# A change to a kernel

A Trainium2 kernel in raw Bass. Each change is traced through the code before it is run; then its result is given, and at the end why.

## The inputs

From the reference program:

~~~python
D_MODEL = 2048
BATCH = 1
SEQ = 256
DEPTH = 2
N_A = DEPTH // 2
N_B = DEPTH - N_A
EXPAND = 2
D_INNER = EXPAND * D_MODEL
SSM_HEAD_DIM = 64
N_SSM_HEADS = D_INNER // SSM_HEAD_DIM
D_STATE = 128
N_GROUPS = 8
HEADS_PER_GROUP = N_SSM_HEADS // N_GROUPS
CONV_W = 4
CONV_DIM = D_INNER + 2 * N_GROUPS * D_STATE
IN_DIM = D_INNER + CONV_DIM + N_SSM_HEADS
CHUNK = 128
DIFF_HEAD_DIM = 64
N_DIFF_HEADS = D_MODEL // (2 * DIFF_HEAD_DIM)
Q_BLOCK = 128
NUM_BUCKETS = 32
MAX_DISTANCE = 128
D_FF = 4 * D_MODEL
NORM_EPS = 1e-6
kernel_name = "yoco_mamba2_diffattn_block"
~~~

The reference program's inputs, by name, type and shape:

~~~text
x: float32 [1, 256, 2048]
a_in_proj: float32 [1, 2048, 10304]
a_conv_w: float32 [1, 4, 6144]
a_conv_b: float32 [1, 6144]
a_dt_bias: float32 [1, 64]
a_A_log: float32 [1, 64]
a_D: float32 [1, 64]
a_gate_norm_w: float32 [1, 4096]
a_out_proj: float32 [1, 4096, 2048]
kv_norm_w: float32 [2048]
w_k: float32 [2048, 2048]
w_v: float32 [2048, 2048]
rel_bias: float32 [32, 16]
b_w_q: float32 [1, 2048, 2048]
b_lambda_q1: float32 [1, 64]
b_lambda_k1: float32 [1, 64]
b_lambda_q2: float32 [1, 64]
b_lambda_k2: float32 [1, 64]
b_subln_w: float32 [1, 128]
b_out_proj: float32 [1, 2048, 2048]
norm_pre_mix: float32 [2, 2048]
norm_post_mix: float32 [2, 2048]
norm_pre_mlp: float32 [2, 2048]
norm_post_mlp: float32 [2, 2048]
mlp_w1: float32 [2, 2048, 8192]
mlp_w2: float32 [2, 8192, 2048]
~~~

## The kernel

This version passes the check below. Parts that the changes do not touch are left out, as marked.

~~~python
from contextlib import ExitStack
import numpy as np
import concourse.bass as bass
from concourse import mybir
F32 = mybir.dt.float32
F32R = mybir.dt.float32r
I32 = mybir.dt.int32
BF16 = mybir.dt.bfloat16
ALU = mybir.AluOpType
ACT = mybir.ActivationFunctionType
AX = mybir.AxisListType.X
P = 128
D = 2048
S = 256
MT = S // P
DI = 2 * D
G = 8
R = 8
# ... lines 19 to 27 left out
HG = 4
# ... lines 29 to 31 left out
BLK = 512
KT = D // P
NT = D // BLK
# ... lines 35 to 39 left out
LEAD = 4
SLAB = 1024
SMALL_LOADS = 9
RING = 4
UNIT = 512
X_PHASE, KV_PHASE, B_PHASE = 32, 32, (0, 0)
SLOT = SLAB + UNIT // 4
SHIFT = {"v": KV_PHASE // 4}
MLP_TURNS = ((4, 7), (5, 5), (6, 6), (7, 7), (4, 4), (5, 5), (6, 6), (7, 7))
TURN_BANKS = (((3, 3), (4, 4), (5, 5), (6, 6), (2, 2), (7, 7), (3, 3), (4, 4)), MLP_TURNS,
# ... lines 50 to 56 stand in the diff
H_PIECE = ((0, 1), (2, 2), (3, 3), (3, 3), (4, 4), (4, 4), (5, 5), (5, 5))
LAST_PARTS = ((0, 0, 512), (1, 0, 256), (1, 256, 512))
AWAKE, FIRST_AWAKE = 30, 16
H_STEPS = MT * len(H_PIECES)
Y_SUMS = MT * NT + 1
SEED_BITS, SEED_SLOPE, SEED_PLUS = 0x5F1FFFF9, 0.703952253, 2.38924456
# ... lines 63 to 82 left out
        self.raw, self.split = n % RING, n % LEAD
        self.used = number + 1
        self.arrived = 16 * (n // RING + 1)
class Phase:
    def __init__(self, slabs, blocks, before, per_block=1):
        self.slabs, self.blocks, self.per_block, self.next = slabs, blocks, per_block, None
        self.first = self.block0 = self.ready0 = 0
# ... lines 90 to 94 left out
    def slab(self, k, t=0, per=0):
        if per == 0 and k >= self.slabs:
            return self.next.slab(k - self.slabs) if self.next else None
        assert per % LEAD == 0 and per % RING == 0
        n = self.first + k
        slab = Slab(n, n + t * per)
        slab.arrived += t * (16 * per // RING)
        return slab
    def features(self, b):
        return self.ready0 + self.per_block * (b + 1)
def shift_ahead(order, k):
    return SHIFT.get(order[k + LEAD][0], 0) if k + LEAD < len(order) else 0
def above(value, floor=0):
    return not isinstance(value, int) or value > floor
def is_last(g, blocks=QG):
    return isinstance(g, int) and g == blocks - 1
class Tally:
    def __init__(self, engine, sem):
        self.engine, self.sem, self.base, self.k, self.at = engine, sem, 0, 0, 0
    def mark(self, ins):
        ins.then_inc(self.sem, 1)
        self.k += 1
    def wait(self, back=0):
        self.engine.wait_ge(self.sem, self.at + self.k - back)
# ... lines 119 to 127 left out
def piece(n):
    return slice(n * D // PIECES, (n + 1) * D // PIECES)
def build(nc, w, out):
    mix = Phase(1 + 20 + 7 * 28 + 8, G, None)
# ... lines 132 to 137 stand in the diff
        return [(n, i) for n, c in names for i in range(c)]
    MIX_FIRST = units(("xs", 5)) + units(("dt", 1)) + units(("xs", 8))[5:] + units(("bc", 4), ("z", 8))
    FIRST_TURNS = {0: (0, 1), 1: (2, 3), 2: (4,), 3: (5,), 4: (6, 7)}
    MIX_BODY = units(("xs", 8), ("bc", 4), ("acc", 8), ("z", 8))
# ... lines 142 to 144 left out
    MLP_BODY = units(("acc0", 8), ("up0", 8), ("acc1", 8), ("up1", 8))
    MLP_LAST = units(("acc0", 8), ("acc1", 8))
# ... lines 147 to 163 left out
    LAST_BANKS = {mix: (5, 6, 7), mlp0: (6, 7, 0), att: (5, 6, 7), mlp1: (6, 7, 0)}
# ... lines 165 to 167 left out
    with ctx:
        def sb(name, shape, dt=F32, stack=ctx):
            return stack.enter_context(nc.sbuf_tensor(name, shape, dt))
        rooms = {}
        def halves(name, shape, phase, stack=ctx):
            n = shape[1] * shape[2]
            room = stack.enter_context(nc.sbuf_tensor(name, [P, 2 * n + phase // 4], F32R, align_bytes=UNIT))
            rooms[name] = room
# ... lines 176 to 179 left out
        def sem(name):
            return ctx.enter_context(nc.semaphore(name))
        h = sb("h", [P, MT, D])
        y = sb("y", [P, MT, D])
        raw = sb("raw", [P, RING, SLAB])
        whi, wlo = halves("whl", [P, LEAD, SLOT], 0)
# ... lines 186 to 191 stand in the diff
        ones = sb("ones", [P, P])
        rs_row = sb("rs_row", [P, S])
        par = sb("par", [P, 4 * P])
        subw = sb("subw", [P, 1])
        diag = sb("diag", [P, MT, P])
        part = sb("part", [P, MT, NT + 1 + PIECES])
        ssy, ssh = part[:, :, 0:NT + 1], part[:, :, NT + 1:]
        stat = sb("stat", [P, 22])
        sum_y, sum_h, rsy, rsh, ssg, rsg, rsa, rs_x, rs_h, rs_a, rs_k = (
# ... lines 201 to 203 left out
        ps = ctx.enter_context(nc.psum_tensor("ps", [P, 8, BLK], F32))
# ... lines 205 to 243 left out
        bhi, blo = [b0[0], b1[0]], [b0[1], b1[1]]
# ... lines 245 to 261 left out
        cum_dram = nc.dram_tensor("cum_scratch", [NH, S], F32, kind="Internal").ap()
        bias_dram = nc.dram_tensor("bias_scratch", [HEADS, P + S], F32, kind="Internal").ap()
        raw_in = [sem(f"raw_in{i}") for i in range(RING)]
        hi_ready, lo_ready, slab_used = sem("hi_ready"), sem("lo_ready"), sem("slab_used")
# ... lines 266 to 270 left out
        postw_in, cum_out, cumb_in, bias_out, tab_in = (
            sem("postw_in"), sem("cum_out"), sem("cumb_in"), sem("bias_out"), sem("tab_in"))
        y_zeroed, acc_added, part_done, part_added = sem("y_zeroed"), sem("acc_added"), sem("part_done"), sem("part_added")
        xt_first, x_first_hi, x_first_lo = sem("xt_first"), sem("x_first_hi"), sem("x_first_lo")
        y_sq, yw_ready, h_new, h_sq, rms_ready = sem("y_sq"), sem("yw_ready"), sem("h_new"), sem("h_sq"), sem("rms_ready")
        rows_cleared = sem("rows_cleared")
        xt_done, x_hi, x_lo = sem("xt_done"), sem("x_hi"), sem("x_lo")
        b_hi, h_ready, u_ready, u_low = sem("b_hi"), sem("h_ready"), sem("u_ready"), sem("u_low")
        xk_hi, xk_lo, rs_spread, rs_row_ready = sem("xk_hi"), sem("xk_lo"), sem("rs_spread"), sem("rs_row_ready")
        dve_chain, act_chain, pool_chain = sem("dve_chain"), sem("act_chain"), sem("pool_chain")
        dt_rows = sem("dt_rows")
        dt_done, dt_v, dt_e, dt_l, da_ready, cum_done, cum_ready = (
            sem("dt_done"), sem("dt_v"), sem("dt_e"), sem("dt_l"), sem("da_ready"), sem("cum_done"), sem("cum_ready"))
        cumt_done, cumt_ready, expd_ready = sem("cumt_done"), sem("cumt_ready"), sem("expd_ready")
        cpar_ready, gcum_ready = sem("cpar_ready"), sem("gcum_ready")
        pre_ready, conv_done, silu_done = sem("pre_ready"), sem("conv_done"), sem("silu_done")
        seg_done, decay_done = sem("seg_done"), sem("decay_done")
        spread_done, xs_ready, pool_ready, cb_ready, mt_ready = (
            sem("spread_done"), sem("xs_ready"), sem("pool_ready"), sem("cb_ready"), sem("mt_ready"))
        state_done, state_ready, y_done, zs_ready = (
            sem("state_done"), sem("state_ready"), sem("y_done"), sem("zs_ready"))
        gated, g_sq, g_added, g_summed, sums_read, ecb_ready = (
            sem("gated"), sem("g_sq"), sem("g_added"), sem("g_summed"), sem("sums_read"), sem("ecb_ready"))
        q_copied, k_copied, v_copied = sem("q_copied"), sem("k_copied"), sem("v_copied")
        lg_done, lg_ready, ex_ready, at_ready, at_t, at_copied = (
            sem("lg_done"), sem("lg_ready"), sem("ex_ready"), sem("at_ready"), sem("at_t"), sem("at_copied"))
        o_done, o_sq, o_ready, ot_done = sem("o_done"), sem("o_sq"), sem("o_ready"), sem("ot_done")
# ... lines 298 to 303 stand in the diff
            def load(s, src, tiles):
                free = sp.lower_val(s.n + 1 - RING if isinstance(s.n, int) else sp.snap(s.n + 1 - RING))
                dst = raw[:, s.raw, :].rearrange("p (t n) -> p t n", t=tiles)
                dma = sp.dma_start(dst, src.rearrange("(t p) n -> p t n", p=P))
                if above(s.n, RING - 1):
                    dma.wait_op(lo_ready, free, "sem-ge")
                dma.then_inc(raw_in[s.raw], 16)
            def tile(mat, row, rows, col, cols):
                return mat[bass.ds(row, rows), bass.ds(col, cols)]
# ... lines 313 to 323 left out
            def rows(dst, lo, vec):
                n = vec.shape[0] // P
                sp.dma_start(dst[lo:lo + n, :], vec.rearrange("(r c) -> r c", c=P)).then_inc(small_in, 16)
            for n in range(PIECES):
                src = w["x"][0, :, piece(n)]
                sp.dma_start(h[:, :, piece(n)], src.rearrange("(t p) n -> p t n", p=P)).then_inc(x_in[n], 16)
# ... lines 330 to 364 left out
            mlp(mlp0, 0)
            def att_load(s, unit, i, g):
                if unit in OUT_BLOCK:
                    out_load(s, i, OUT_BLOCK[unit])
                else:
                    load(s, tile({"q": w_q, "k": w_k, "v": w_v}[unit], 256 * i, 256, g * BLK, BLK), 2)
            def out_load(s, i, b):
                load(s, tile(o_proj, b * BLK + 256 * (i % 2), 256, BLK * (i // 2), BLK), 2)
            for g in range(QG):
                for k, (unit, i) in enumerate(ATT[g]):
                    att_load(att.slab(ATT_STARTS[g] + k), unit, i, g)
# ... lines 376 to 386 stand in the diff
            chain = Tally(pool, pool_chain)
            g_ = nc.gpsimd
            g_.memset(pre[:, :, 0:TAPS - 1], 0.0)
            g_.memset(ones[:, :], 1.0)
            chain.mark(g_.memset(ident[:, :], 0.0))
            chain.mark(g_.memset(causal[:, :], 1.0))
            chain.wait()
            g_.affine_select(out=ident[:, :], in_=ident[:, :], compare_op=ALU.not_equal, fill=1.0, base=0,
# ... lines 395 to 407 left out
            for b in range(BUCKETS):
                lo, hi = P + bounds[b], P + bounds[b + 1]
                last = g_.tensor_copy(bias_row[:, lo:hi], relrow[:, b:b + 1].to_broadcast([HEADS, hi - lo]))
            chain.mark(last)
            chain.wait()
# ... lines 413 to 426 left out
            def group(g):
                if above(g):
                    pool.wait_ge(silu_done, 2 * g)
                for lo, n, at0 in ((0, 4, g * 4), (4, 1, 32 + g), (5, 1, 40 + g)):
                    for tp in range(TAPS + 1):
                        col = P * (1 + tp // 2) + 48 * (tp % 2)
# ... lines 433 to 443 left out
                src = cum_dram[bass.ds(g * R, R), :].rearrange("r s -> (r s)").partition_broadcast(P)
# ... lines 445 to 466 left out
            pool.dma_start(postw[:, :], w["norm_post_mix"][0].partition_broadcast(P)).then_inc(postw_in, 16)
# ... lines 468 to 476 left out
            def tab_load(g):
                src = bass.AP(tensor=bias_dram.tensor, offset=g * (HG * (P + S)) + 1,
                              ap=[[1, P], [P + S, HG], [1, S]])
                pool.dma_start(tab[:, :, :], src).then_inc(tab_in, 16)
# ... lines 481 to 488 left out
            zero_y(3)
        @block.scalar
        def _(act):
            chain = Tally(act, act_chain)
# ... lines 493 to 501 stand in the diff
                act.wait_ge(h_new, H_STEPS * (r - 1) + MT * (p + 3))
                if p >= 2:
                    act.wait_ge(h_sq, MT * PIECES * r + MT * (p - 1))
                for t in range(MT):
                    square_sum(MT * (p % 2) + t, h[:, t, piece(p)], ssh[:, t, p:p + 1], h_sq)
            def x_tile(r, i, j, dst, col):
                k = 2 * i + j
                return sc.activation(dst[:, k, :], ps[:, TURN_BANKS[r][i][j], j * S:(j + 1) * S], ACT.Copy,
                                     scale=par[:, col + k:col + k + 1])
            def x_half(r, i, dst, col, done):
                act.wait_ge(xt_done, KT // 2 * r + i + 1)
                x_tile(r, i, 0, dst, col)
                x_tile(r, i, 1, dst, col).then_inc(done, 1)
# ... lines 515 to 517 left out
            def xk_half(i):
                act.wait_ge(x_lo, KT + i + 1)
                x_tile(2, i, 0, khi, 64)
                x_tile(2, i, 1, khi, 64).then_inc(xk_hi, 1)
            def x_first(r, col):
                act.wait_ge(xt_first, r)
                x_tile(r, 0, 0, xhi, col).then_inc(x_first_hi, 1)
                act.wait_ge(xt_done, KT // 2 * r + 1)
                x_tile(r, 0, 1, xhi, col).then_inc(x_hi, 1)
# ... lines 527 to 529 left out
            def output_norm(ph, r, i):
                added = NT * (ph.block0 + ph.blocks - 1)
                for nt in {2: (0,), 4: (1,), 6: (2,)}.get(i, ()):
                    act.wait_ge(acc_added, added + nt + 1)
                    for t in range(MT):
                        square_sum(MT * (nt % 2) + t, y[:, t, nt * BLK:(nt + 1) * BLK], ssy[:, t, nt:nt + 1], y_sq)
                if i < 7:
                    return
                for n, (t, lo, hi) in enumerate(LAST_PARTS):
                    if n < 2:
                        act.wait_ge(part_added, 2 * r + n + 1)
                    else:
                        act.wait_ge(acc_added, added + NT)
                    sc.activation(junk[:, MT + t, lo:hi], y[:, t, (NT - 1) * BLK + lo:(NT - 1) * BLK + hi], ACT.Square,
                                  accum_out=ssy[:, t, NT - 1 + n // 2:NT + n // 2]).then_inc(y_sq, 1)
# ... lines 545 to 559 left out
            def scale_x(n):
                lo, hi = X_PIECES[n]
# ... lines 562 to 642 left out
            def steps(ph, first_k, order, body, t=0, per=0, urgent=False, early=None):
                for k, (unit, i) in enumerate(order):
                    ahead = ph.slab(first_k + k + LEAD, t, per)
                    if early:
                        early(unit, i, ph.slab(first_k + k, t, per))
                    if urgent and k >= len(order) - 2:
                        body(unit, i)
                        if ahead:
                            split(ahead, shift_ahead(order, k))
                        continue
                    if ahead:
                        split(ahead, shift_ahead(order, k))
                        act.wait_ge(hi_ready, ahead.used)
                    else:
                        act.wait_ge(slab_used, ph.slab(first_k + k).used)
                    body(unit, i)
# ... lines 659 to 663 left out
            def mlp(ph, r, col):
                x_first(r, col)
                h_squares(r, 0)
                def low_sums(unit, i, s, b):
                    if i == 7 and unit in UP_BLOCK:
                        act.wait_ge(slab_used, s.used)
                        act.wait_ge(h_ready, ph.features(b + UP_BLOCK[unit] - 1))
                        sc.activation(relu[:, :, :].rearrange("p n (f s) -> p (n f) s", f=2), ps[:, 0:4, S:],
                                      ACT.Copy).then_inc(u_low, 1)
# ... lines 673 to 678 left out
                def first_step(unit, i):
                    if (unit, i) in MLP_X_TURNS:
                        x_halves(r, (MLP_X_TURNS[unit, i],), col)
# ... lines 682 to 687 left out
                        up(1, 1)
                def step(unit, i, b):
                    if i == 7 and unit in UP_BLOCK:
                        up(UP_BLOCK[unit] % 2, b + UP_BLOCK[unit])
# ... lines 692 to 698 stand in the diff
                    n = HG * p + i
                    if j == plan.logits[i] + 1:
                        act.wait_ge(lg_ready, n + 1)
                        for c in range(2):
                            sc.activation(lg[i % 2][:, c, 0:S], lg[i % 2][:, c, 0:S], ACT.Exp,
                                          bias=nmax[i % 2][:, c:c + 1], accum_out=psum_[i % 2][:, c:c + 1])
                            last = sc.activation(lg[i % 2][:, c, S:], lg[i % 2][:, c, S:], ACT.Exp,
                                                 bias=nmax[i % 2][:, 2 + c:3 + c], accum_out=psum_[i % 2][:, 2 + c:3 + c])
                        last.then_inc(ex_ready, 1)
                    if j == plan.turn_weights[i]:
                        act.wait_ge(at_t, n + 1)
                        sc.activation(att_t[:, :], ps[:, plan.weights_bank, 0:S + P], ACT.Copy).then_inc(at_copied, 1)
# ... lines 711 to 714 left out
                    if j == plan.turn_out[i]:
                        act.wait_ge(ot_done, n + 1)
                        sc.activation(att_b[p][0][:, i, :], ps[:, plan.turned_banks[i], 0:S], ACT.Copy, scale=subw[:, :]).then_inc(b_hi, 1)
            def att_step(first, g, unit, i):
# ... lines 719 to 726 left out
                if (unit, i) == ("k", 7 if first else 0):
                    sc.activation(qt[:, :, :].rearrange("p f s -> p (f s)"), ps[:, 0:2, :].rearrange("p b n -> p (b n)"),
                                  ACT.Copy).then_inc(q_copied, 1)
# ... lines 730 to 733 left out
                if i == 7 and unit == "v":
                    for t in range(MT):
                        last = sc.activation(v[:, t, :], ps[:, 5 + t, :], ACT.Copy, scale=rsh[:, t:t + 1])
# ... lines 737 to 739 left out
            x_first(2, 16)
            xk_half(0)
            h_squares(2, 0)
            for g in range(QG):
# ... lines 744 to 779 stand in the diff
                times_square(rs_a, rs_k)
                plus_times(rs_a, rs_a, -1.25 / CUBIC, rs_a)
                plus_times(dst, rs_a, 1.875, dst)
                chain.wait()
            def diagonal(rs, done):
                for t in range(MT):
                    ve.tensor_scalar(diag[:, t, :], ident[:, :], rs[:, t:t + 1], None, ALU.mult).then_inc(done, 1)
            def steps(ph, first_k, order, body, t=0, per=0, urgent=False, early=None, late=None):
                for k, (unit, i) in enumerate(order):
                    ahead = ph.slab(first_k + k + LEAD, t, per)
                    if early:
                        early(unit, i)
                    if urgent and k == len(order) - 3:
                        dve.wait_ge(slab_used, ph.slab(first_k + k).used)
                        body(unit, i)
                        if ahead:
                            split(ahead)
# ... lines 797 to 804 stand in the diff
                        continue
                    if ahead:
                        split(ahead, shift_ahead(order, k))
                        dve.wait_ge(lo_ready, ahead.used)
                    else:
                        dve.wait_ge(slab_used, ph.slab(first_k + k).used)
                    body(unit, i)
            def add_output(ph, b, i, banks=OUT_BANKS):
                if i % 2 == 0:
                    return
                nt = i // 2
                cols = y[:, :, nt * BLK:(nt + 1) * BLK]
                bank = banks[nt]
                if ph is mix:
# ... lines 819 to 821 left out
                    last.then_inc(acc_added, 1)
                    return
                ve.tensor_tensor(out=cols, in0=cols, in1=ps[:, bank:bank + 2, :], op=ALU.add).then_inc(acc_added, 1)
# ... lines 825 to 843 left out
            def weigh_y(r, nt, halves=range(MT)):
                dve.wait_ge(postw_in, 16 * (r + 1))
                dve.wait_ge(y_sq, Y_SUMS * (r + 1) if nt == NT - 1 else Y_SUMS * r + MT * (nt + 1))
                cols = slice(nt * BLK, (nt + 1) * BLK)
                ts = slice(halves[0], halves[-1] + 1)
                ins = ve.tensor_tensor(out=y[:, ts, cols], in0=y[:, ts, cols],
                                       in1=postw[:, cols].unsqueeze(1).to_broadcast([P, len(halves), BLK]), op=ALU.mult)
                if halves[-1] == MT - 1:
                    ins.then_inc(yw_ready, 1)
            def last_output(ph, r, i):
# ... lines 854 to 856 left out
                for n, (t, lo, hi) in enumerate(LAST_PARTS):
# ... lines 858 to 861 left out
                    cols, total = y[:, t, (NT - 1) * BLK + lo:(NT - 1) * BLK + hi], ps[:, LAST_BANKS[ph][n], lo:hi]
                    if ph is mix:
                        ins = ve.scalar_tensor_tensor(out=cols, in0=total, scalar=rsg[:, t:t + 1], in1=cols,
                                                      op0=ALU.mult, op1=ALU.add)
                    else:
                        ins = ve.tensor_tensor(out=cols, in0=cols, in1=total, op=ALU.add)
# ... lines 868 to 871 left out
            def residual(r, n):
                lo, hi = H_PIECES[n]
                dve.wait_ge(yw_ready, NT * r + lo // BLK + 1)
                for t in range(MT):
                    ve.scalar_tensor_tensor(out=h[:, t, lo:hi], in0=y[:, t, lo:hi], scalar=rsy[:, t:t + 1],
                                            in1=h[:, t, lo:hi], op0=ALU.mult, op1=ALU.add).then_inc(h_new, 1)
            def y_factor(r, nt):
                weigh_y(r, nt, (0,))
                dve.wait_ge(y_sq, Y_SUMS * (r + 1))
                link(ve.reduce_sum(sum_y, ssy, AX))
                inverse_rms(rsy, sum_y, D, 1e-6)
            def boundary(r, ph, col):
# ... lines 884 to 887 left out
                x_tile(r + 1, 0, 0, xhi, xlo, col).then_inc(x_first_lo, 1)
                dve.wait_ge(x_hi, KT // 2 * (r + 1) + 1)
                x_tile(r + 1, 0, 1, xhi, xlo, col).then_inc(x_lo, 1)
                residual(r, 2)
                if ph is att:
                    xk_halves((0,))
                    split(ph.slab(2))
                    residual(r, 3)
                    x_halves(r + 1, (1,), col)
                    split(ph.slab(3))
                    xk_halves((1,))
                    return
                split(ph.slab(2))
                residual(r, 3)
# ... lines 902 to 916 stand in the diff
                                                   in1=hi[:, f, :].bitcast(F32), op0=ALU.mult, op1=ALU.subtract)
                last.then_inc(h_ready, 1)
            def gate_factor(g):
                dve.wait_ge(g_summed, g)
                ve.tensor_copy(ssg, ps[:, 7, 0:MT]).then_inc(sums_read, 1)
                dve.wait_ge(sums_read, g)
                inverse_rms(rsg, ssg, BLK, 1e-5)
            ve.memset(par_rows[:, :, :], 0.0).then_inc(rows_cleared, 1)
            chain.mark(ve.memset(ssy[:, 0, NT:], 0.0))
            inverse_rms_of_h(0)
            for t in range(MT):
                lo, hi = X_PIECES[0]
                ve.tensor_scalar(y[:, t, lo:hi], h[:, t, lo:hi], rsh[:, t:t + 1], None, ALU.mult).then_inc(x_scaled[0], 1)
# ... lines 930 to 992 left out
            def convolve(first, g, unit):
                lo, hi = (0, 4) if unit == "xs" else (4, 6)
# ... lines 995 to 1001 left out
                for tap in range(1, TAPS):
                    for f in range(lo, hi):
                        chain.wait(back=hi - lo - 1)
                        ins = ve.scalar_tensor_tensor(
# ... lines 1006 to 1072 left out
            def mlp(ph, r, col):
# ... lines 1074 to 1119 left out
                def step(unit, i, b):
                    if unit[:3] == "acc":
                        add_output(ph, b + int(unit[3:]), i, MLP_OUT_BANKS)
                    if i == 2 and unit in ("acc0", "acc1"):
                        unit_lo(int(unit == "acc0"), b + (1 if unit == "acc0" else 2))
                steps(ph, 0, MLP_FIRST, first_step)
                dve.wait_ge(y_zeroed, r + 1)
                with dve.Fori(0, 7) as t:
# ... lines 1128 to 1133 stand in the diff
            boundary(1, att, 16)
            def attend(j, p, plan=USUAL_PLAN):
                for i in range(HG):
                    n = HG * p + i
                    if j == plan.logits[i]:
# ... lines 1139 to 1141 left out
                        for t, cols, bias in ((1, slice(0, S), tab[:, i, ::-1]), (0, slice(S, S + P), tab[:, i, P - 1::-1])):
# ... lines 1143 to 1146 left out
                        chain.wait(back=1)
                        ve.tensor_reduce(nmax[i % 2][:, 0:2], l[:, :, 0:S], AX, ALU.max, negate=True)
                        chain.wait()
                        ve.tensor_reduce(nmax[i % 2][:, 2:4], l[:, :, S:], AX, ALU.max, negate=True).then_inc(lg_ready, 1)
# ... lines 1151 to 1177 left out
            def att_step(first, g, unit, i):
# ... lines 1179 to 1195 left out
                if (unit, i) == ("k", 7):
                    if first:
                        dve.wait_ge(rs_row_ready, 2)
                    ve.tensor_tensor(out=kt_[:, :, :], in0=ps[:, 3:5, :].rearrange("p b (f s) -> p (b f) s", f=2),
                                     in1=rs_row[:, :].unsqueeze(1).to_broadcast([P, HG, S]), op=ALU.mult).then_inc(k_copied, 1)
# ... lines 1201 to 1208 left out
            dve.wait_ge(subw_ready, 1)
            for g in range(QG):
                steps(att, ATT_STARTS[g], ATT[g], lambda u, i: att_step(g == 0, g, u, i))
            steps(att, ATT_STARTS[QG], ACC, lambda u, i: last_output(att, 2, i), urgent=True,
# ... lines 1213 to 1219 stand in the diff
            def three(outs, lhs, rhs, start, stop):
                (lh, ll), (rh, rl) = lhs, rhs
                te.matmul(outs, lh, rh, start=start, stop=False, skip_group_check=True)
# ... lines 1223 to 1229 stand in the diff
                for f in range(cols // P):
                    for j in range(tiles):
                        k = i * tiles + j
                        dst = ps[:, banks[f // 2], (f % 2 + half) * S:(f % 2 + half + 1) * S]
                        c = slice(f * P, (f + 1) * P)
                        last = three(dst, (wh[:, j, c], wl[:, j, c]), (x[0][:, k, :], x[1][:, k, :]),
                                     start=(k == 0 and f % 2 + half == 0), stop=(i == last_i and j == tiles - 1))
                last.then_inc(slab_used, 1)
            def feature_major_wide(s, i):
                pe.wait_ge(lo_ready, s.n + 1)
                wh, wl = slot(s, 2)
                for f in range(4):
                    for j in range(2):
# ... lines 1243 to 1246 left out
                        last = te.matmul(ps[:, f, 0:S], wl[:, j, c], xhi[:, k, :], start=False, stop=k == KT - 1,
                                         skip_group_check=True)
                last.then_inc(slab_used, 1)
            def token_major(s, i, slabs, bank, x, tiles=2, cols=BLK, lo=0):
                pe.wait_ge(lo_ready, s.n + 1)
                wh, wl = slot(s, tiles, lo)
                for t in range(MT):
                    for j in range(tiles):
                        k = i * tiles + j
                        c = slice(t * P, (t + 1) * P)
                        if cols == BLK:
                            dst, start = ps[:, bank + t, :], k == 0
                        else:
                            dst, start = ps[:, bank, t * cols:(t + 1) * cols], k == 0 and t == 0
# ... lines 1261 to 1263 left out
            def last_slabs(ph, s, i, x):
                pe.wait_ge(lo_ready, s.n + 1)
                wh, wl = slot(s, 2)
# ... lines 1267 to 1274 left out
            def head_major(s):
                pe.wait_ge(lo_ready, s.n + 1)
                wh, wl = slot(s, KT)
# ... lines 1278 to 1286 left out
            def output(ph, s, i, b, block, banks=OUT_BANKS, ends=False):
                nt = i // 2
# ... lines 1289 to 1321 left out
            def first_slab(r, s):
                transpose_x(r, 0)
                pe.wait_ge(lo_ready, s.n + 1)
                wh, wl = slot(s, 2)
                outs = [ps[:, f // 2, f % 2 * S:(f % 2 + 1) * S] for f in range(4)]
                cols = [slice(f * P, (f + 1) * P) for f in range(4)]
# ... lines 1328 to 1338 left out
            def keep_awake(times=AWAKE, bank=AWAKE_BANK):
                for n in range(times):
                    te.transpose(ps[:, bank, (n % 4) * P:(n % 4 + 1) * P], ident[:, :], ident[:, :])
# ... lines 1342 to 1370 left out
            def mix_step(first, g, unit, i, s):
# ... lines 1372 to 1424 left out
                if (unit, i) == ("z", 7):
                    if not first:
                        pe.wait_ge(acc_added, 4 * added)
                    for c in range(MT):
                        pe.wait_ge(mt_ready, 2 * g + c + 1)
                        for r in range(R):
                            col = (r // 2 % 2) * S + c * P
# ... lines 1432 to 1438 left out
            def decays():
                pe.wait_ge(da_ready, 1)
                for c in range(MT):
                    te.matmul(ps[:, 7, c * NH:(c + 1) * NH], causal[:, :], da[:, c, :], start=True, stop=True,
                              skip_group_check=True)
                te.matmul(ps[:, 7, 2 * NH:3 * NH], ones[:, :], da[:, 0, :], start=True, stop=True,
                          skip_group_check=True).then_inc(cum_done, 1)
            def sum_squares(g):
                pe.wait_ge(g_added, g)
                for c in range(MT):
                    last = te.matmul(ps[:, 7, c:c + 1], zs[:, 0, c * P:(c + 1) * P], ones[:, 0:1], start=True, stop=True,
                                     skip_group_check=True)
# ... lines 1451 to 1466 left out
            for k, (unit, i) in enumerate(ACC):
                if i % 2 == 0:
                    pe.wait_ge(acc_added, 4 * (G - 1) + (2 if i == 6 else i // 2 - 2))
                output(mix, mix.slab(217 + k), i, G - 1, last_b, MIX_OUT_BANKS, ends=True)
            keep_awake()
            def mlp(ph, r):
# ... lines 1473 to 1479 left out
                def step(unit, i, b, s, ends=False):
                    if unit in UP_BLOCK:
                        up(s, i, b + UP_BLOCK[unit], UP_BLOCK[unit] % 2)
                    else:
                        output(ph, s, i, b + int(unit[3:]), (bhi[int(unit[3:])], blo[int(unit[3:])]), MLP_OUT_BANKS, ends)
                for k, (unit, i) in enumerate(MLP_FIRST):
                    if k == 0:
                        first_slab(r, ph.slab(0))
                    else:
                        if unit == "up":
                            pe.wait_ge(x_lo, KT // 2 * r + i + 1)
                        step(unit, i, 0, ph.slab(k))
                    if (unit, i) in MLP_X_TURNS:
                        transpose_x(r, MLP_X_TURNS[unit, i])
                    if (unit, i) == RS_SPREAD:
                        spread_rs(r)
# ... lines 1496 to 1502 stand in the diff
            def attend(j, p, plan=USUAL_PLAN):
                for i in range(HG):
                    n = HG * p + i
                    if j == plan.logits[i]:
                        if i > 0:
                            pe.wait_ge(lg_ready, n)
                        for c in range(2):
                            cs = slice(c * DH, (c + 1) * DH)
                            te.matmul(ps[:, 2 + 5 * c, 0:S], qt[cs, i, P:], kt_[cs, i, :], start=True, stop=True,
                                      skip_group_check=True)
# ... lines 1513 to 1515 left out
                    if j == plan.out[i]:
# ... lines 1517 to 1519 left out
                        te.matmul(ps[:, plan.out_bank, P:2 * P], att_t[:, 0:P], v[:, 0, i * P:(i + 1) * P], start=True, stop=False,
                                  skip_group_check=True)
                        te.matmul(ps[:, plan.out_bank, P:2 * P], att_t[:, P:2 * P], v[:, 1, i * P:(i + 1) * P], start=False, stop=True,
                                  skip_group_check=True)
                        te.matmul(ps[:, plan.out_bank, 0:P], att_t[:, 2 * P:], v[:, 0, i * P:(i + 1) * P], start=True, stop=True,
                                  skip_group_check=True).then_inc(o_done, 1)
# ... lines 1526 to 1540 left out
            def att_step(first, g, unit, i, s):
# ... lines 1542 to 1561 left out
                if unit in "qk" and not first:
                    if (unit, i) == ("q", 0):
                        pe.wait_ge(v_copied, g)
                    if (unit, i) == ("q", 3):
                        pe.wait_ge(acc_added, NT * (att.block0 + ADDED_BLOCKS[g]))
                    attend(i + 8 * (unit == "k"), g - 1)
            for k, (unit, i) in enumerate(ATT[0]):
                if k == 0:
                    first_slab(2, att.slab(0))
                else:
                    if unit == "q":
                        pe.wait_ge(x_lo, KT + i + 1)
# ... lines 1574 to 1579 left out
                    spread_rs(2)
            for g in range(1, QG):
                for k, (unit, i) in enumerate(ATT[g]):
                    att_step(False, g, unit, i, att.slab(ATT_STARTS[g] + k))
            for k, (unit, i) in enumerate(ACC):
# ... lines 1585 to 1598 stand in the diff
          "mlp_w1", "mlp_w2"]
def kernel(**inputs):
    import concourse.bacc as bacc
    from concourse.bass_utils import run_bass_kernel_spmd
# ... lines 1603 to 1611 left out
~~~

## The check

Each version is built for the chip and then run in the instruction-level simulator with its race detector on. The run must end, and the outputs must be finite and agree with the reference within bounds. A version can fail by a data race, a semaphore race, a deadlock, NaN or inf, wrong values, a read of memory that it has not written, or a refusal by the build. The simulator fills memory that was never written with NaN and refuses most reads of bytes that still belong to an earlier tile. The race detector takes semaphore waits and drains, with what follows from them, as order. Queue order serves between TensorE's matmuls and transposes, except in the row-tile case below; on another engine it does not order a compute instruction's write after an earlier compute instruction's read, whatever the distance. It also counts as data races, when nothing orders them, two engines on one PSUM bank and 32-partition quadrant, reads included; two matmuls from different row tiles of one tiling mode into one bank and quadrant; and two Pool instructions in which different Q7 cores both read or both write the same 16 partitions, the cores being counted from each operand's start partition. A wait on an engine's compute instruction covers its earlier compute instructions. Most reads of SBUF or PSUM bytes last written under another tensor's name are refused, padding included.

## Change 1, to the kernel above

~~~diff
--- before.py
+++ after.py
@@ -50,7 +50,11 @@
               ((5, 7), (6, 6), (2, 2), (7, 7), (5, 5), (6, 6), (2, 2), (7, 7)), MLP_TURNS)
 SPREAD_BANK = (None, 6, 2, 6)
 AWAKE_BANK = 2
-END_BANKS = (1, 2, 3, 4)
+END_BANKS = {2: 1, 3: 2}
+END_PARTS = ((0, 0, 0, 512), (0, 1, 0, 512), (0, 2, 0, 512), (0, 3, 0, 512),
+             (1, 0, 0, 512), (1, 1, 0, 512), (1, 2, 0, 512), (1, 3, 0, 256), (1, 3, 256, 512))
+END_PART_BANKS = (0, 1, 2, 3, 4, 5, 6, 7, 0)
+END_AWAKE = 10
 X_PIECES = ((0, 256), (256, 512), (512, 1024), (1024, 1536), (1536, 2048))
 X_PIECE = (0, 1, 2, 2, 3, 3, 4, 4)
 H_PIECES = ((0, 128), (128, 256), (256, 512), (512, 1024), (1024, 1536), (1536, 2048))
@@ -132,6 +136,8 @@
     mlp0 = Phase(8 + 7 * 32 + 24, FF // BLK, mix)
     att = Phase(4 * 24 + 4 * 8, QG, mlp0, per_block=HG)
     mlp1 = Phase(8 + 7 * 32 + 24, FF // BLK, att)
+    END_K = 248
+    END_SLABS = mlp1.first + END_K
     in_proj, out_proj = w["a_in_proj"][0], w["a_out_proj"][0]
     w_q, w_k, w_v, o_proj = w["b_w_q"][0], w["w_k"], w["w_v"], w["b_out_proj"][0]
     def units(*names):
@@ -186,6 +192,11 @@
         xhi, xlo = halves("xhl", [P, KT, S], X_PHASE)
         xboth = rooms["xhl"][:, X_PHASE // 4:].rearrange("p (q k n) -> p q k n", q=2, k=KT)
         b0 = halves("bhl0", [P, 4, S], B_PHASE[0])
+        def slot_of(s, lo=0):
+            if isinstance(s.n, int) and END_SLABS <= s.n < END_SLABS + LEAD:
+                start = X_PHASE // 4 + (s.n - END_SLABS) * SLAB
+                return [rooms["xhl"][:, start + i * KT * S:start + i * KT * S + SLAB] for i in range(2)]
+            return [t[:, s.split, lo:lo + SLAB] for t in (whi, wlo)]
         postw = sb("postw", [P, D])
         junk = sb("junk", [P, 2 * MT, BLK], BF16)
         ident = sb("ident", [P, P])
@@ -298,6 +309,7 @@
         lam_ready, lam_e, subw_ready = sem("lam_ready"), sem("lam_e"), sem("subw_ready")
         end_diag, end_done, end_h, end_copied, stored = (
             sem("end_diag"), sem("end_done"), sem("end_h"), sem("end_copied"), sem("stored"))
+        end_part, end_added, end_weighed = sem("end_part"), sem("end_added"), sem("end_weighed")
         block = ctx.enter_context(nc.Block())
         @block.sync
         def _(sp):
@@ -376,11 +388,11 @@
             for k, (unit, i) in enumerate(ACC):
                 out_load(att.slab(ATT_STARTS[QG] + k), i, QG - 1)
             mlp(mlp1, 1)
-            for nt in range(NT):
+            for t, nt, ready, count in ((0, 0, end_h, 1), (0, 1, end_h, 2), (0, 2, end_h, 3), (0, 3, end_h, 4),
+                                        (1, 0, end_h, 5), (1, 2, end_copied, 1), (1, 1, end_h, 6), (1, 3, end_copied, 2)):
                 cols = slice(nt * BLK, (nt + 1) * BLK)
-                for t, ready in enumerate((end_h, end_copied)):
-                    sp.wait_ge(ready, nt + 1)
-                    sp.dma_start(out[0, t * P:(t + 1) * P, cols], h[:, t, cols]).then_inc(stored, 16)
+                sp.wait_ge(ready, count)
+                sp.dma_start(out[0, t * P:(t + 1) * P, cols], h[:, t, cols]).then_inc(stored, 16)
             sp.wait_ge(stored, 16 * MT * NT)
         @block.gpsimd
         def _(pool):
@@ -493,9 +505,11 @@
             sc = nc.scalar
             def split(s, lo=0):
                 act.wait_ge(raw_in[s.raw], s.arrived)
-                if above(s.n, LEAD - 1):
+                if isinstance(s.n, int) and s.n >= END_SLABS + LEAD:
+                    act.wait_ge(slab_used, s.n - 2 * LEAD + 1)
+                elif above(s.n, LEAD - 1):
                     act.wait_ge(slab_used, s.n - LEAD + 1)
-                sc.activation(whi[:, s.split, lo:lo + SLAB], raw[:, s.raw, :], ACT.Copy).then_inc(hi_ready, 1)
+                sc.activation(slot_of(s, lo)[0], raw[:, s.raw, :], ACT.Copy).then_inc(hi_ready, 1)
             def square_sum(slot, src, dst, done):
                 sc.activation(junk[:, slot, 0:src.shape[-1]], src, ACT.Square, accum_out=dst).then_inc(done, 1)
             def h_squares(r, p):
@@ -692,7 +706,16 @@
                 steps(ph, 0, MLP_FIRST, first_step)
                 with act.Fori(0, 7) as t:
                     steps(ph, 16, MLP_BODY, lambda u, i: step(u, i, 2 * t), t, 32, early=lambda u, i, s: low_sums(u, i, s, 2 * t))
-                steps(ph, 240, MLP_LAST, lambda u, i: output_norm(ph, r, i) if u == "acc1" else None, urgent=True)
+                if ph is mlp0:
+                    steps(ph, 240, MLP_LAST, lambda u, i: output_norm(ph, r, i) if u == "acc1" else None, urgent=True)
+                    return
+                steps(ph, 240, MLP_LAST[:12], lambda u, i: None)
+                for n, (t, nt, lo, hi) in enumerate(END_PARTS):
+                    act.wait_ge(end_added, n + 1)
+                    if n >= 2 * MT:
+                        act.wait_ge(y_sq, Y_SUMS * r + n - 2 * MT + 1)
+                    col = nt + (lo > 0)
+                    square_sum(n % (2 * MT), y[:, t, nt * BLK + lo:nt * BLK + hi], ssy[:, t, col:col + 1], y_sq)
             mlp(mlp0, 1, 32)
             def attend(j, p, plan=USUAL_PLAN):
                 for i in range(HG):
@@ -744,36 +767,38 @@
                 steps(att, ATT_STARTS[g], ATT[g], lambda u, i: att_step(g == 0, g, u, i))
             steps(att, ATT_STARTS[QG], ACC, lambda u, i: output_norm(att, 2, i), urgent=True)
             mlp(mlp1, 3, 48)
-            for nt in range(NT):
-                act.wait_ge(end_done, nt + 1)
-                sc.activation(h[:, 1, nt * BLK:(nt + 1) * BLK], ps[:, END_BANKS[nt], :], ACT.Copy).then_inc(end_copied, 1)
+            for n, (nt, bank) in enumerate(END_BANKS.items()):
+                act.wait_ge(end_done, n + 1)
+                sc.activation(h[:, 1, nt * BLK:(nt + 1) * BLK], ps[:, bank, :], ACT.Copy).then_inc(end_copied, 1)
         @block.vector
         def _(dve):
             chain = Tally(dve, dve_chain)
             ve = nc.vector
             def split(s, lo=0):
                 dve.wait_ge(hi_ready, s.n + 1)
-                ve.tensor_tensor(out=wlo[:, s.split, lo:lo + SLAB], in0=raw[:, s.raw, :],
-                                 in1=whi[:, s.split, lo:lo + SLAB].bitcast(F32),
+                hi, low = slot_of(s, lo)
+                ve.tensor_tensor(out=low, in0=raw[:, s.raw, :], in1=hi.bitcast(F32),
                                  op=ALU.subtract).then_inc(lo_ready, 1)
             def link(ins):
                 chain.mark(ins)
                 chain.wait()
-            def inverse_rms(dst, src, n, eps):
+            def inverse_rms(dst, src, n, eps, halves=range(MT)):
                 def each(ins):
-                    for c in (slice(0, 1), slice(1, 2)):
-                        chain.wait(back=1)
-                        chain.mark(ins(c))
+                    for t in halves:
+                        chain.wait(back=len(halves) - 1)
+                        chain.mark(ins(slice(t, t + 1)))
                 def times_square(out, scale):
                     each(lambda c: ve.scalar_tensor_tensor(out=out[:, c], in0=dst[:, c], scalar=scale[:, c], in1=dst[:, c],
                                                            op0=ALU.mult, op1=ALU.mult))
                 def plus_times(out, a, plus, b):
                     each(lambda c: ve.scalar_tensor_tensor(out=out[:, c], in0=a[:, c], scalar=plus, in1=b[:, c],
                                                            op0=ALU.add, op1=ALU.mult))
+                ts = slice(halves[0], halves[-1] + 1)
                 for out, by in ((rs_x, 1.0), (rs_h, -SEED_SLOPE), (rs_k, CUBIC)):
-                    chain.mark(ve.tensor_scalar(out, src, by / n, by * eps, ALU.mult, ALU.add))
+                    chain.mark(ve.tensor_scalar(out[:, ts], src[:, ts], by / n, by * eps, ALU.mult, ALU.add))
                 chain.wait(back=2)
-                chain.mark(ve.tensor_scalar(dst.bitcast(I32), rs_x.bitcast(I32), -0.5, float(SEED_BITS), ALU.mult, ALU.add))
+                chain.mark(ve.tensor_scalar(dst[:, ts].bitcast(I32), rs_x[:, ts].bitcast(I32), -0.5, float(SEED_BITS),
+                                            ALU.mult, ALU.add))
                 chain.wait()
                 times_square(rs_a, rs_h)
                 plus_times(dst, rs_a, SEED_SLOPE * SEED_PLUS, dst)
@@ -797,8 +822,6 @@
                         late()
                         continue
                     if urgent and k == len(order) - 2:
-                        if ph is mlp1:
-                            weigh_y(3, 2)
                         continue
                     if urgent and k == len(order) - 1:
                         body(unit, i)
@@ -902,15 +925,56 @@
                 x_halves(r + 1, (1,), col)
                 weigh_y(r, 2, (1,))
                 split(ph.slab(3))
-            def last_norm(r):
-                y_factor(r, 3)
+            def end_add(n):
+                t, nt, lo, hi = END_PARTS[n]
+                cols = y[:, t, nt * BLK + lo:nt * BLK + hi]
+                dve.wait_ge(end_part, n + 1)
+                ve.tensor_tensor(out=cols, in0=cols, in1=ps[:, END_PART_BANKS[n], lo:hi], op=ALU.add).then_inc(end_added, 1)
+            def end_weigh(n):
+                t, nt, lo, hi = END_PARTS[n]
+                cols = slice(nt * BLK + lo, nt * BLK + hi)
+                dve.wait_ge(y_sq, Y_SUMS * 3 + n + 1)
+                ve.tensor_tensor(out=y[:, t, cols], in0=y[:, t, cols], in1=postw[:, cols], op=ALU.mult).then_inc(end_weighed, 1)
+            def end_factor(t):
+                dve.wait_ge(y_sq, Y_SUMS * 3 + (Y_SUMS if t else NT))
+                link(ve.reduce_sum(sum_y[:, t:t + 1], ssy[:, t, :], AX))
+                inverse_rms(rsy, sum_y, D, 1e-6, (t,))
+            def end_residual(n):
+                t, nt = END_PARTS[n][:2]
+                cols = slice(nt * BLK, (nt + 1) * BLK)
+                dve.wait_ge(end_weighed, n + 1)
+                ve.scalar_tensor_tensor(out=h[:, t, cols], in0=y[:, t, cols], scalar=rsy[:, t:t + 1], in1=h[:, t, cols],
+                                        op0=ALU.mult, op1=ALU.add).then_inc(end_h, 1)
+            def last_norm():
+                dve.wait_ge(postw_in, 16 * 4)
+                dve.wait_ge(acc_added, NT * (mlp1.block0 + mlp1.blocks - 1))
+                end_add(0)
+                end_add(1)
+                end_weigh(0)
+                end_add(2)
+                end_weigh(1)
+                end_add(3)
+                end_weigh(2)
+                end_factor(0)
+                end_weigh(3)
+                end_residual(0)
+                end_add(4)
+                end_residual(1)
+                end_weigh(4)
+                end_residual(2)
+                end_add(5)
+                end_residual(3)
+                end_weigh(5)
+                end_add(6)
+                end_add(7)
+                end_weigh(6)
+                end_add(8)
+                end_weigh(7)
+                end_factor(1)
                 ve.tensor_scalar(diag[:, 1, :], ident[:, :], rsy[:, 1:2], None, ALU.mult).then_inc(end_diag, 1)
-                for nt in range(NT):
-                    if nt == 2:
-                        weigh_y(r, 3, (1,))
-                    cols = slice(nt * BLK, (nt + 1) * BLK)
-                    ve.scalar_tensor_tensor(out=h[:, 0, cols], in0=y[:, 0, cols], scalar=rsy[:, 0:1], in1=h[:, 0, cols],
-                                            op0=ALU.mult, op1=ALU.add).then_inc(end_h, 1)
+                end_weigh(8)
+                end_residual(4)
+                end_residual(5)
             def block_lo(hi, lo):
                 for f in range(4):
                     last = ve.scalar_tensor_tensor(out=lo[:, f, :], in0=yg[:, f, :], scalar=gpar[:, f:f + 1],
@@ -1128,6 +1192,9 @@
                     chain.enter(t, 6)
                     steps(ph, 16, MLP_BODY, lambda u, i: step(u, i, 2 * t), t, 32, early=lambda u, i: sums_first(u, i, 2 * t))
                 chain.leave(7, 6)
+                if ph is mlp1:
+                    steps(ph, 240, MLP_LAST[:12], lambda u, i: step(u, i, 14) if u == "acc0" else None)
+                    return
                 steps(ph, 240, MLP_LAST, lambda u, i: last_output(ph, r, i) if u == "acc1" else step(u, i, 14), urgent=True,
                       early=lambda u, i: weigh_first(r, i) if u == "acc1" else None, late=lambda: weigh_y(r, 1))
             mlp(mlp0, 1, 32)
@@ -1213,7 +1280,7 @@
                   early=lambda u, i: weigh_first(2, i), late=lambda: weigh_y(2, 1))
             boundary(2, mlp1, 48)
             mlp(mlp1, 3, 48)
-            last_norm(3)
+            last_norm()
         @block.tensor
         def _(pe):
             te = nc.tensor
@@ -1223,7 +1290,7 @@
                 te.matmul(outs, lh, rl, start=False, stop=False, skip_group_check=True)
                 return te.matmul(outs, ll, rh, start=False, stop=stop, skip_group_check=True)
             def slot(s, tiles, lo=0):
-                return [t[:, s.split, lo:lo + SLAB].rearrange("p (t n) -> p t n", t=tiles) for t in (whi, wlo)]
+                return [t.rearrange("p (t n) -> p t n", t=tiles) for t in slot_of(s, lo)]
             def feature_major(s, i, banks, x, tiles=2, cols=BLK, half=0, last_i=7):
                 pe.wait_ge(lo_ready, s.n + 1)
                 wh, wl = slot(s, tiles)
@@ -1496,7 +1563,7 @@
                 with pe.Fori(0, 7) as t:
                     for k, (unit, i) in enumerate(MLP_BODY):
                         step(unit, i, 2 * t, ph.slab(16 + k, t, 32))
-                for k, (unit, i) in enumerate(MLP_LAST):
+                for k, (unit, i) in enumerate(MLP_LAST if ph is mlp0 else MLP_LAST[:8]):
                     step(unit, i, 14, ph.slab(240 + k), ends=unit == "acc1")
             mlp(mlp0, 1)
             keep_awake()
@@ -1585,14 +1652,33 @@
                 output(att, att.slab(ATT_STARTS[QG] + k), i, QG - 1, att_b[QG - 1], ends=True)
             keep_awake()
             mlp(mlp1, 3)
-            blocks = [(ps[:, END_BANKS[nt], :], slice(nt * BLK, (nt + 1) * BLK)) for nt in range(NT)]
-            pe.wait_ge(acc_added, NT * (mlp1.block0 + mlp1.blocks) - 1)
-            for dst, cols in blocks:
-                te.matmul(dst, ident[:, :], h[:, 1, cols], start=True, stop=False, skip_group_check=True)
+            def end_output(n):
+                t, nt, lo, hi = END_PARTS[n]
+                if n == NT:
+                    pe.wait_ge(acc_added, NT * (mlp1.block0 + mlp1.blocks - 1))
+                if n == len(END_PARTS) - 1:
+                    pe.wait_ge(end_added, 1)
+                for i in range(2):
+                    s = mlp1.slab(END_K + 2 * nt + i)
+                    pe.wait_ge(lo_ready, s.n + 1)
+                    wh, wl = slot(s, 2)
+                    for j in range(2):
+                        k, c = 2 * i + j, slice(t * P, (t + 1) * P)
+                        last = three(ps[:, END_PART_BANKS[n], lo:hi], (bhi[1][:, k, c], blo[1][:, k, c]),
+                                     (wh[:, j, lo:hi], wl[:, j, lo:hi]), start=k == 0, stop=k == 3)
+                last.then_inc(end_part, 1)
+            pe.wait_ge(h_ready, mlp1.features(mlp1.blocks - 1))
+            for n in range(len(END_PARTS)):
+                end_output(n)
+            pe.wait_ge(end_added, NT)
+            for nt, bank in END_BANKS.items():
+                te.matmul(ps[:, bank, :], ident[:, :], h[:, 1, nt * BLK:(nt + 1) * BLK], start=True, stop=False, skip_group_check=True)
+            keep_awake(END_AWAKE, END_PART_BANKS[3])
             pe.wait_ge(end_diag, 1)
-            for nt, (dst, cols) in enumerate(blocks):
-                pe.wait_ge(yw_ready, 3 * NT + nt + 1)
-                te.matmul(dst, diag[:, 1, :], y[:, 1, cols], start=False, stop=True, skip_group_check=True).then_inc(end_done, 1)
+            for nt, bank in END_BANKS.items():
+                pe.wait_ge(end_weighed, 9 if nt == NT - 1 else MT * NT - 1)
+                te.matmul(ps[:, bank, :], diag[:, 1, :], y[:, 1, nt * BLK:(nt + 1) * BLK], start=False, stop=True,
+                          skip_group_check=True).then_inc(end_done, 1)
 INPUTS = ["x", "a_in_proj", "a_conv_w", "a_conv_b", "a_dt_bias", "a_A_log", "a_D", "a_gate_norm_w", "a_out_proj",
           "kv_norm_w", "w_k", "w_v", "rel_bias", "b_w_q", "b_lambda_q1", "b_lambda_k1", "b_lambda_q2", "b_lambda_k2",
           "b_subln_w", "b_out_proj", "norm_pre_mix", "norm_post_mix", "norm_pre_mlp", "norm_post_mlp",
~~~

### Trace

1. The hunks in order.
- Constants: `END_BANKS` {2:1, 3:2}, nine `END_PARTS`, `END_PART_BANKS` (0..7, 0), `END_AWAKE`.
- `END_K = 248` and `END_SLABS = mlp1.first + 248`.
- `slot_of` sends slabs 248..251 of mlp1 into the room `xhl`.
- Three semaphores: `end_part`, `end_added`, `end_weighed`.
- SP: eight stores in a new order, on `end_h` and `end_copied`.
- Scalar: a new `split` wait, mlp1's tail with nine squares, final copies from banks 1 and 2.
- Vector: `split` through `slot_of`, `inverse_rms` with `halves`, the `weigh_y(3, 2)` branch gone, `end_*` helpers, new `last_norm`, mlp1 steps cut to 12.
- Tensor: `slot` through `slot_of`, mlp1's list cut to 8, `end_output`, two identity/diag pairs.

2. Slab numbers. Mix has 1+20+196+8 = 225 slabs, mlp0 256, att 128, so mlp1.first is 609 and `END_SLABS` is 857. Relative slabs 0..15 are first, 16..239 body, 240..247 `acc0`, 248..255 `acc1`. `steps(ph, 240, MLP_LAST[:12])` has ahead = 244..255, all existing, so every slab is split and the `else` branch is never taken. In the `Fori`, `s.n` is no int. Its last trip reaches slabs 240..243, which are below 248, so the fallback to `whi`/`wlo` is right there.

3. Addresses in `xhl`. The room has 2·4096 + 8 elements. Slab 248 takes 8..1032 for hi and 4104..5128 for lo; slab 251 takes 3080..4104 and 7176..8200. That ends exactly at the room's end, without overlap. Writer and reader use the same tensor name.

4. Does PE still read x there? The last `up1` slab is 239. ACT's split of 248 waits for `slab_used` at relative 245, so slab 244 is finished and 239 before it. DVE writes lo only after `hi_ready` of that slab, which inherits this. Earlier DVE reads of `xhi` fed `x_lo`, on which PE waited. No reader remains.

5. Slots of 252..255. The new wait is `s.n - 2 * LEAD + 1`: slab 252 waits for 245, slab 255 for 248. The previous tenants of those `whl` slots are 244..247, because 248..251 went elsewhere. `acc0` on PE brings `slab_used` to exactly 248. Nothing increments it afterwards and nothing asks for more. Raw slots are freed by `lo_ready`, so SP does not wait for it directly.

6. Does `add_output` still follow its matmuls? For `acc0` k = 1, ahead is 245, whose ACT split waits for `slab_used` 242, so slab 241 is done. For k = 7, ahead is 251, still on the old wait, relative 248, so slab 247 is done. The weaker wait starts at k = 8, where the DVE body is empty. The transitive order holds.

7. PE entry into the end. `h_ready` at `features(15)` comes from DVE's `unit_lo(1, 15)` at `acc0` i = 2, past the hi features and the sums of banks 0..3. The body of `unit_lo` is left out; `h_ready` is the printed gate for low features, and `low_sums` reads banks 0..3 before it. Parts 0..3 write banks 0..3. Part 4 waits for `acc_added` NT·(block0+15), which is every `acc0` addition, before bank 4. Part 8 reuses bank 0 after `end_added` 1, which is part 0's read.

8. Contraction. For nt = 3, i = 1: slab 248+7 = 255, j = 1, k = 3. Operands are `bhi[1][:, 3, c]` and a [128, 512] or [128, 256] slice. Starts are at k = 0, stops at k = 3, with twelve matmuls per part. One group is open per bank, and by the Trainium skill's PSUM page a start clears the `has_written` bits of a whole bank on the quadrants that the matmul writes, here all of them. Would that harm part 8? Bank 0's old sum has been read, so no. Repeated use of the slabs by t = 0 and t = 1 is safe, since nothing overwrites them.

9. DVE additions. `last_norm` waits for its own `acc_added` total before `end_add(0)`, so the read of `y` follows the prior write. `end_add(n)` waits for `end_part` n+1. Its reads meet PE only in other banks: during part 8, PE is in bank 0 and DVE has already read it once.

10. Squares. r = 3 gives base 27. ACT square n waits for `end_added` n+1; from n = 4 it also waits for `y_sq` 28+n-4, so `junk` slot n%4 has been left by n-4. Columns: t = 0 takes 0..3, with column 4 zero from the initial memset; t = 1 takes 0..4. The total is nine, equal to `Y_SUMS` = 2·4+1. `end_factor(0)` waits for 31, `end_factor(1)` for 36. `end_weigh(n)` waits for 28+n, so it overwrites `y` only after the square has read it.

11. `inverse_rms` with one half: `each` waits with back=0, so every dependent step sees its predecessor. The three opening marks then `back=2` cover `rs_x`, and the next full wait covers `rs_h` and `rs_k`. With two halves back is 1 and the columns 0, 1, as before. The final `chain.wait()` covers `rsy` before the residual or diag scalar; the Trainium skill's Vector page says the DRAIN gives no such safety, and here the semaphore does.

12. Residuals. `end_residual(0..3)` need `end_weighed` 1..4, all issued. `(4)` and `(5)` need 5 and 6. They write h[1] nt 0 and 1. PE's identity matmuls read nt 2 and 3, so the sets are disjoint. ACT writes nt 2 and 3 after `end_done` 1 and 2, past those reads.

13. PE tail. `end_added` 4 frees banks 0..3, so identity writes in 1 and 2 and `keep_awake` in 3 meet no reader. The awake starts clear bits only in bank 3, so the groups in 1 and 2 survive. nt = 2 is part 6, weighed at 7 = MT·NT-1; nt = 3 is parts 7 and 8, at 9. ACT copies bank 1 while PE may write bank 2, a different bank.

14. Could it deadlock? DVE `end_add(8)` needs PE part 8, which needs `end_added` 1 only. ACT square 0 comes after its twelve steps, whose waits end at `slab_used` 248, given by PE before its end parts. DVE reaches `end_weigh(8)` after `end_diag`, and PE's wait for 9 follows. No cycle. SP asks `end_h` up to 6, `end_copied` up to 2 and `stored` 128 for eight stores; all are reached.

15. Removed users. r = 3's `part_done`, `part_added` and `yw_ready` vanish together with their printed waiters. `postw_in` 64 is still waited for. SBUF does not grow. Operands are legal: one PSUM input per DVE instruction, PSUM outputs by PE only.

16. Forecast: nothing found fails. The riskiest new access is the write of slabs 248..251 over x and of 252..255 under the relaxed wait. It is closed by `act.wait_ge(slab_used, s.n - 2 * LEAD + 1)` and, for the first four, by the old wait together with the last `up1` at 239. The remainder of risk lies in left-out lines such as `unit_lo` and `MLP_OUT_BANKS`.

Verdict before the run: it passes the check (chance of passing: 88 in 100).

### Result

The version passed the check. It also gave the right result on a Trainium2 chip.

## Why change 1 passed

A near version failed with a data race:

~~~text
PsumBankConflict: PSUM bank conflict (core 0): PE WRITE(ps) and the earlier DVE READ(ps) both use PSUM bank 5, partitions 0-31, and nothing orders them: the earlier instruction is DVE instruction #2594 and engine PE is only synchronized with DVE instructions through #2574.
Prior Instruction I-6981 : DVE TensorTensor wait:S[end_part]>=6 out=[dt.float32@y_set+2560:[[4096, 128], [1, 512]]] in=[dt.float32@y_set+2560:[[4096, 128], [1, 512]], dt.float32@ps_set+2560:[[4096, 128], [1, 512]]] op=AluOpType.add  update:S[end_added]++1
[cut]
~~~

From that version to this one:

~~~diff
--- before.py
+++ after.py
@@ -1671,8 +1671,8 @@
             for n in range(len(END_PARTS)):
                 end_output(n)
-            pe.wait_ge(end_added, 3)
+            pe.wait_ge(end_added, NT)
             for nt, bank in END_BANKS.items():
                 te.matmul(ps[:, bank, :], ident[:, :], h[:, 1, nt * BLK:(nt + 1) * BLK], start=True, stop=False, skip_group_check=True)
-            keep_awake(END_AWAKE, END_PART_BANKS[5])
+            keep_awake(END_AWAKE, END_PART_BANKS[3])
             pe.wait_ge(end_diag, 1)
             for nt, bank in END_BANKS.items():
~~~

The place where the near version broke is the PE tail, which reuses PSUM banks while DVE is still adding later parts. After the nine `end_output` calls, PE writes identity sums into banks 1 and 2 and awake transposes into `END_PART_BANKS[3]`, bank 3. DVE reads those banks in `end_add(1)`, `end_add(2)` and `end_add(3)`. `pe.wait_ge(end_added, NT)` asks for 4, so all three reads are complete. Bank 3 has no later user.

The near version waited for 3 and put the transposes into `END_PART_BANKS[5]`, bank 5. Its message names the DVE `TensorTensor` with `wait:S[end_part]>=6`, reading `ps_set+2560`. That is `end_add(5)`, whose completion is the sixth `end_added`. PE was ordered only through DVE #2574, and the read was #2594. The wait for 3 covers `end_add(2)`, and in the printed order `end_add(5)` is the twentieth DVE instruction after it, which fits the two numbers. The PE write is a `keep_awake` transpose, the only tail write that used bank 5. `end_diag` could not help, since PE waits for it after `keep_awake`.

The deciding rule is in the check's text and the message: two engines on one PSUM bank and 32-partition quadrant need an order. The Trainium skill's PSUM page says such an overlap raises a collision error on trn2. The near version on a chip: not run.

The trace in hindsight. The forecast was right. Step 13 decided it: `end_added` at 4 covers the reads of banks 1, 2 and 3, the only banks that the tail writes. The near version's wait for 3 covered banks 1 and 2 but not its third bank, 5, whose read is the sixth addition.

Step 13, "`end_added` 4 frees banks 0..3": false for bank 0. Part 8 refills it and its read is the ninth addition; the tail does not write bank 0.

Step 14, "needs `end_added` 1 only": part 8 also waits for `lo_ready` of slabs 254 and 255. Those splits need at most `slab_used` at relative 248, so no cycle follows.

Step 7 rested on left-out lines, the body of `unit_lo` and `MLP_OUT_BANKS`. The pass settles these doubts for the simulator, and the chip run gave the right result.

To carry over. When a kernel's tail reuses PSUM banks for keep-awake transposes or new sums, match each reused bank with the last read of it by another engine, and check that the wait before the write counts up to that read.
